# A change to a kernel

A Trainium2 kernel in Tile. Each change is traced through the code before it is run; then its result is given, and at the end why.

## The inputs

From the reference program:

~~~python
D_MODEL = 2048
BATCH = 1
SEQ = 256
DEPTH = 1
CHUNK = 64
D_MIX = D_MODEL
D_MLSTM = D_MIX // 2
MLSTM_HEADS = 4
MLSTM_HEAD_DIM = D_MLSTM // MLSTM_HEADS
D_RGLRU = D_MIX - D_MLSTM
RG_BLOCKS = 8
RG_BLOCK_DIM = D_RGLRU // RG_BLOCKS
CONV_WIDTH = 4
RG_C = 8.0
D_FF = 5632
FFN_WEIGHT = 0.5
ALPHA = float((2 * DEPTH) ** 0.25)
BETA = float((8 * DEPTH) ** -0.25)
LN_EPS = 1e-5
N_SUBLAYERS = 3
IN_COLS = 4 * D_MLSTM + 2 * MLSTM_HEADS + 2 * D_RGLRU
kernel_name = "hybrid_mlstm_rglru_macaron_block"
_drawn_inputs = setup_inputs
def setup_inputs(seed: int = 0) -> dict:
    key = jax.random.key(seed)
    ks = jax.random.split(key, 24)
    nrm = jax.random.normal
    f32 = jnp.float32
    x = nrm(ks[0], (BATCH, SEQ, D_MODEL), f32)
    c = nrm(ks[1], (BATCH, D_MODEL), f32)
    w_ada = nrm(ks[2], (DEPTH, D_MODEL, N_SUBLAYERS * 3 * D_MODEL), f32) * D_MODEL ** -0.5
    b_ada = 0.01 * nrm(ks[3], (DEPTH, N_SUBLAYERS * 3 * D_MODEL), f32)
    ffn1_w13 = nrm(ks[4], (DEPTH, D_MODEL, 2 * D_FF), f32) * D_MODEL ** -0.5
    ffn1_w2 = nrm(ks[5], (DEPTH, D_FF, D_MODEL), f32) * (D_FF ** -0.5 * BETA)
    w_in = nrm(ks[6], (DEPTH, D_MODEL, IN_COLS), f32) * D_MODEL ** -0.5
    f_start = 4 * D_MLSTM + MLSTM_HEADS
    b_in = 0.01 * nrm(ks[7], (DEPTH, IN_COLS), f32)
    b_in = b_in.at[:, f_start:f_start + MLSTM_HEADS].add(
        jnp.linspace(3.0, 6.0, MLSTM_HEADS, dtype=f32))
    mlstm_norm_g = 1.0 + 0.02 * nrm(ks[8], (DEPTH, MLSTM_HEADS, MLSTM_HEAD_DIM), f32)
    rg_conv_w = nrm(ks[9], (DEPTH, CONV_WIDTH, D_RGLRU), f32) * CONV_WIDTH ** -0.5
    rg_conv_b = 0.01 * nrm(ks[10], (DEPTH, D_RGLRU), f32)
    rg_wa = nrm(ks[11], (DEPTH, RG_BLOCKS, RG_BLOCK_DIM, RG_BLOCK_DIM), f32) * RG_BLOCK_DIM ** -0.5
    rg_ba = 0.01 * nrm(ks[12], (DEPTH, D_RGLRU), f32)
    rg_wx = nrm(ks[13], (DEPTH, RG_BLOCKS, RG_BLOCK_DIM, RG_BLOCK_DIM), f32) * RG_BLOCK_DIM ** -0.5
    rg_bx = 0.01 * nrm(ks[14], (DEPTH, D_RGLRU), f32)
    a_pow = jax.random.uniform(ks[15], (DEPTH, D_RGLRU), f32, 0.9, 0.999)
    p = a_pow ** (1.0 / RG_C)
    rg_lambda = jnp.log(p) - jnp.log1p(-p)
    w_out = nrm(ks[16], (DEPTH, D_MIX, D_MODEL), f32) * (D_MIX ** -0.5 * BETA)
    ffn2_w13 = nrm(ks[17], (DEPTH, D_MODEL, 2 * D_FF), f32) * D_MODEL ** -0.5
    ffn2_w2 = nrm(ks[18], (DEPTH, D_FF, D_MODEL), f32) * (D_FF ** -0.5 * BETA)
    ln_g = 1.0 + 0.02 * nrm(ks[19], (DEPTH, N_SUBLAYERS, D_MODEL), f32)
    ln_b = 0.01 * nrm(ks[20], (DEPTH, N_SUBLAYERS, D_MODEL), f32)
    return {"x": x, "c": c, "w_ada": w_ada, "b_ada": b_ada,
            "ffn1_w13": ffn1_w13, "ffn1_w2": ffn1_w2,
            "w_in": w_in, "b_in": b_in, "mlstm_norm_g": mlstm_norm_g,
            "rg_conv_w": rg_conv_w, "rg_conv_b": rg_conv_b,
            "rg_wa": rg_wa, "rg_ba": rg_ba, "rg_wx": rg_wx, "rg_bx": rg_bx,
            "rg_lambda": rg_lambda, "w_out": w_out,
            "ffn2_w13": ffn2_w13, "ffn2_w2": ffn2_w2,
            "ln_g": ln_g, "ln_b": ln_b}
def setup_inputs(seed=0):
    import zlib
    import numpy as np
    out = dict(_drawn_inputs(seed))
    spreads = {}
    factors = {'b_ada': 4.294,
     'mlstm_norm_g': 8.0,
     'rg_conv_b': 8.0,
     'rg_ba': 8.0,
     'rg_bx': 8.0,
     'ln_b': 2.912}
    for name, (base, spread) in spreads.items():
        noise = np.random.default_rng([zlib.crc32(name.encode()), seed]).standard_normal(out[name].shape)
        drawn = base * np.exp(spread * noise) if base else spread * noise
        out[name] = __import__('jax').numpy.asarray(drawn.astype(out[name].dtype))
    for name, factor in factors.items():
        out[name] = (out[name] * factor).astype(out[name].dtype)
    return out
~~~

## The kernel

This version passes the check below. Parts that the changes do not touch are left out, as marked.

~~~python
from contextlib import ExitStack, contextmanager
from itertools import chain
import numpy as np
import concourse.bass as bass
import concourse.tile as tile
from concourse import mybir
from concourse._compat import with_exitstack
from concourse.masks import make_identity
F32 = mybir.dt.float32
F32R = mybir.dt.float32r
AF = mybir.ActivationFunctionType
ALU = mybir.AluOpType
P = 128
D = 2048
S = 256
KT = D // P
NT = S // P
DFF = 5632
NFF = DFF // P
H = 4
DH = 256
CW = 4
RG_C = 8.0
ALPHA = float(2.0 ** 0.25)
EPS = 1e-5
GRP = 8
STAGES = (2, 3, 3, 4, 4)
RAMP = 24
EARLY = (0, 1, 2)
RAMP_RATE = (1.0, 0.67, 0.89, 0.67, 0.6)
FFN1_RATE = 0.6
MIX_RATE = 0.55
FFN2_RATE = 0.3
MOD_ACT = (3, 2)
SLOT = 2176
AFF = 1536
NORM_DVE = 1024
@with_exitstack
def block_kernel(ctx: ExitStack, tc: tile.TileContext, a: dict, out: bass.AP):
    nc = tc.nc
    cst = ctx.enter_context(tc.tile_pool(name="cst", bufs=1))
    big = ctx.enter_context(tc.tile_pool(name="big", bufs=1))
    wp = ctx.enter_context(tc.tile_pool(name="wp", bufs=1))
    psp = ctx.enter_context(tc.tile_pool(name="psp", bufs=8, space=bass.MemoryType.PSUM))
    sm = ctx.enter_context(tc.tile_pool(name="sm", bufs=4))
    ph = ctx.enter_context(tc.tile_pool(name="ph", bufs=1))
    def slot(name, dtype=F32):
        return ph.tile([P, SLOT], dtype, tag="slot", bufs=6, name=name)
    def spare():
        return [slot(w, F32R)[:, 0:2048] for w in ("sh", "sl")]
    def bank(name):
        return psp.tile([P, 512], F32, tag="ps", name=name)
    def raw_tile(name):
        return wp.tile([P, 2048], F32, tag="raw", bufs=4, name=name)
    credit = [0.0, 0.0]
    fine = [False]
    def load(src, name, into=None):
        tick()
        raw = raw_tile("r" + name)
        nc.sync.dma_start(raw, src)
        return raw, name, into
    def split(tile, act, low):
        raw, name, into = tile
        hi, lo = into() if into else [wp.tile([P, 2048], F32R, tag=w, bufs=3, name=w[0] + name) for w in ("hi", "lo")]
        step = 512 if fine[0] else 2048
        cols = [slice(c, c + step) for c in range(0, 2048, step)]
        for w in cols:
            act.copy(cut(hi, w), like(raw[:, w], hi))
        for w in cols:
            low.tensor_sub(cut(lo, w), like(raw[:, w], lo), cut(hi, w).bitcast(F32))
        return hi, lo
    def load_w(src, name, into=None):
        return split(load(src, name, into), nc.scalar, nc.vector)
    def cut(t, w):
        return t[:, w] if len(t.shape) == 2 else t[:, w.start // P:w.stop // P, :]
    def like(ap, t):
        return ap if len(t.shape) == 2 else ap.rearrange("p (a b) -> p a b", b=P)
    class Pinned:
        def __init__(self, engine):
            self.engine = engine
            self.last = None
        def __getattr__(self, op):
            def issue(*args, **kw):
                self.last = getattr(self.engine, op)(*args, **kw)
                tc.keep_in_program_order(self.last)
                return self.last
            return issue
    V, A, G, T = (Pinned(e) for e in (nc.vector, nc.scalar, nc.gpsimd, nc.tensor))
    @contextmanager
    def behind():
        with ExitStack() as stack:
            for e in (V, A, G):
                stack.enter_context(tc.issue_after(e.last.ins))
            yield
    ident = cst.tile([P, P], F32, name="ident")
    make_identity(nc, ident)
    mhalf = cst.tile([P, 1], F32, name="mhalf")
    nc.gpsimd.memset(mhalf, -0.5)
    def rows_of(ps, col):
        for k in range(4):
            nc.tensor.matmul(ps[:, k * P:(k + 1) * P], col[:, k:k + 1].to_broadcast([P, P]), ident,
                             start=True, stop=True)
    scb = big.tile([P, D], F32, name="scb")
    sc = cst.tile([P, KT], F32, name="sc")
    nc.scalar.dma_start(sc, a["c"])
    nc.scalar.activation(sc, sc, AF.Silu)
    for n in range(4):
        ps = bank(f"pc{n}")
        rows_of(ps, sc[:, 4 * n:4 * n + 4])
        nc.scalar.copy(scb[:, n * 512:(n + 1) * 512], ps)
    x = big.tile([P, NT, D], F32, name="x")
    u2 = big.tile([P, KT, 2, S], F32R, name="u2")
    uh, ul = u2[:, :, 0, :], u2[:, :, 1, :]
    badac = cst.tile([P, 3, 3, KT], F32, name="badac")
    adac = cst.tile([P, 3, 3, KT], F32, name="adac")
    modc = adac[:, :, 0:2, :]
    gate = big.tile([P, D], F32, name="gate")
    todo = list(enumerate(_ada_tiles()))
    def ada_tile():
        i, (s, j, kt) = todo.pop(0)
        raw = raw_tile(f"ada{i}")
        nc.sync.dma_start(raw, a["w_ada"][i])
        nc.vector.tensor_tensor_reduce(raw, raw, scb, 1.0, badac[:, s, j, kt:kt + 1], ALU.mult, ALU.add,
                                       adac[:, s, j, kt:kt + 1])
    def ada_until(s, j, kt):
        while any(key == (s, j, kt) for _, key in todo):
            ada_tile()
    def tick():
        credit[0] += credit[1]
        while todo and credit[0] >= 1.0:
            credit[0] -= 1.0
            ada_tile()
    def gate_rows(s, weight):
        for n in range(4):
            ps = bank(f"adag{s}{n}")
            rows_of(ps, adac[:, s, 2, 4 * n:4 * n + 4])
            nc.scalar.mul(gate[:, n * 512:(n + 1) * 512], ps, weight)
    def rstd_of(var, name):
        v = sm.tile([P, 1], F32, tag="ve", name="ve" + name)
        nc.gpsimd.tensor_scalar_add(v, var, EPS)
        r = sm.tile([P, 1], F32, tag="rs", name="rs" + name)
        nc.gpsimd.tensor_tensor(r, v, mhalf, op=ALU.pow)
        return r
    def stats_of(src, name):
        st = sm.tile([P, 4, 6], F32, tag="st", name="st" + name)
        for n in range(4):
            nc.vector.bn_stats(st[:, n, :], src[:, n * 512:(n + 1) * 512])
        return st
    def aggr(st, name):
        mv = sm.tile([P, 2], F32, tag="mv", name="mv" + name)
        nc.vector.bn_aggr(mv, st.rearrange("p a b -> p (a b)"))
        return mv, rstd_of(mv[:, 1:2], name)
    def moments(st, nm):
        mv, r = aggr(st, nm)
        b = sm.tile([P, 1], F32, tag="nb", name="nb" + nm)
        nc.scalar.mul(b, mv[:, 0:1], -1.0)
        nc.scalar.activation(b, b, AF.Copy, scale=r)
        return mv, r, b
    def normed(st, t, n, nm, on_vector=0):
        mv, r, b = moments(st, nm)
        for k in range(0, D, 512):
            c = slice(k, k + 512)
            if k < on_vector:
                nc.vector.tensor_scalar(n[:, c], x[:, t, c], mv[:, 0:1], r, op0=ALU.subtract, op1=ALU.mult)
            else:
                nc.scalar.activation(n[:, c], x[:, t, c], AF.Identity, bias=b, scale=r)
    def modulate(s, ns, k0, k):
        for kt in range(k0, k0 + k, 2):
            w = min(2, k0 + k - kt)
            ps = bank(f"tu{s}_{kt}")
            for j in range(w):
                for t in range(NT):
                    nc.tensor.transpose(ps[:, j * S + t * P:j * S + (t + 1) * P],
                                        ns[t][:, (kt + j) * P:(kt + j + 1) * P], ident)
            u = sm.tile([P, 2, S], F32, tag="u", bufs=2, name=f"u{s}_{kt}")
            for j in range(w):
                nc.scalar.activation(u[:, j, :], ps[:, j * S:(j + 1) * S], AF.Identity,
                                     bias=modc[:, s, 0, kt + j:kt + j + 1],
                                     scale=modc[:, s, 1, kt + j:kt + j + 1])
            nc.scalar.copy(uh[:, kt:kt + w, :], u[:, 0:w, :])
            nc.vector.tensor_sub(ul[:, kt:kt + w, :], u[:, 0:w, :], uh[:, kt:kt + w, :].bitcast(F32))
    def ln_rows(s):
        gb = []
        for w in ("ln_g", "ln_b"):
            r = raw_tile(f"{w}{s}")
            nc.sync.dma_start(r, a[w][s:s + 1, :].to_broadcast([P, D]))
            gb.append(r)
        return gb
    def stat_w(ps, hl, w0=0, k0=0, k=KT, first=True, last=True):
        hi, lo = hl
        for j in range(k):
            w = slice(w0 + j * P, w0 + (j + 1) * P)
            st = first and j == 0
            sp = last and j == k - 1
            nc.tensor.matmul(ps, hi[:, w], uh[:, k0 + j, :], start=st, stop=False)
            nc.tensor.matmul(ps, hi[:, w], ul[:, k0 + j, :], start=False, stop=False)
            nc.tensor.matmul(ps, lo[:, w], uh[:, k0 + j, :], start=False, stop=sp)
    def stat_u(ps, hl):
        hi, lo = hl
        for k in range(KT):
            w = slice(k * P, (k + 1) * P)
            nc.tensor.matmul(ps, hi[:, w], u2[:, k].rearrange("p w b -> p (w b)"), start=k == 0, stop=False)
            nc.tensor.matmul(ps[:, 0:S], lo[:, w], uh[:, k, :], start=False, stop=k == KT - 1)
    def mov_t(ps, hl, acth, actl, k0, t, first, last):
        hi, lo = hl
        tk = slice(t * P, (t + 1) * P)
        for j in range(4):
            w = slice(j * 512, (j + 1) * 512)
            o = like(ps, hi)
            nc.tensor.matmul(o, acth[:, k0 + j, tk], cut(hi, w), start=first and j == 0, stop=False)
            nc.tensor.matmul(o, acth[:, k0 + j, tk], cut(lo, w), start=False, stop=False)
            mm = nc.tensor.matmul(o, actl[:, k0 + j, tk], cut(hi, w), start=False, stop=last and j == 3)
        return mm
    pend = []
    def later(tiles, work):
        pend.append([tiles, work])
    def tile_done(mm):
        for p in pend:
            p[0] -= 1
        while pend and pend[0][0] <= 0:
            with tc.issue_after(mm.ins):
                pend.pop(0)[1]()
    def flush():
        while pend:
            pend.pop(0)[1]()
    def mov_w(pss, hl, acth, actl, k0, first, last):
        for t in range(NT):
            mm = mov_t(pss[t], hl, acth, actl, k0, t, first, last)
        tile_done(mm)
    def half(t):
        return lambda: [u[:, :, t * P:(t + 1) * P] for u in (uh, ul)]
    def rows(k):
        return lambda: [u2[:, i:i + 4].rearrange("p a w b -> p (a w b)") for i in (k, k + 4)]
    def residual(s, t, n, y, sts):
        c = slice(n * 512, (n + 1) * 512)
        g = sm.tile([P, 512], F32, tag="gy", bufs=2, name=f"gy{s}{t}{n}")
        nc.vector.tensor_mul(g, y, gate[:, c])
        (nc.gpsimd if sts else nc.vector).tensor_add(x[:, t, c], x[:, t, c], g)
        if sts:
            nc.vector.bn_stats(sts[t][:, n, :], x[:, t, c])
    def scale_x():
        for t in range(NT):
            A.mul(x[:, t, :], x[:, t, :], ALPHA)
    def rstd_in_order(var, nm, sign=1.0):
        v = sm.tile([P, 1], F32, tag="ve", name="ve" + nm)
        G.tensor_scalar(v, var, sign, EPS, op0=ALU.mult, op1=ALU.add)
        r = sm.tile([P, 1], F32, tag="rs", name="rs" + nm)
        G.tensor_tensor(r, v, mhalf, op=ALU.pow)
        return r
    def boundary(s, ps, hls, order, mm, sts, following):
# ... lines 251 to 256 left out
        if following:
            late = [k for k in range(4) if k not in ready]
            fw.update((k, load(tiles[k], f"{nm}{k}")) for k in late)
            sbt = sm.tile([P, 2], F32, tag="sb", bufs=1, name=f"sb{s}")
            sb, sbs = sbt[:, 0:1], sbt[:, 1:2]
        def products(t):
            for n in order[t]:
                if (t, n) not in ps:
                    ps[t, n] = bank(f"tl{s}{t}{n}")
                mm(ps[t, n], t, n)
        def take(t, n):
            gy = sm.tile([P, 512], F32, tag="gy", bufs=2, name=f"gy{s}{t}{n}")
            V.tensor_mul(gy, ps[t, n], gate[:, cs[n]])
            yield
            V.tensor_add(x[:, t, cs[n]], x[:, t, cs[n]], gy)
            yield
            V.bn_stats(sts[t][:, n, :], x[:, t, cs[n]])
            yield
        def norm(t):
            mv = sm.tile([P, 2], F32, tag="mv", name=f"mvp{s}{t}")
            V.bn_aggr(mv, sts[t].rearrange("p a b -> p (a b)"))
            r = rstd_in_order(mv[:, 1:2], f"p{s}{t}")
            sq = sm.tile([P, 2, 4], F32, tag="sq", bufs=2, name=f"sq{s}{t}")
            for c in cs:
                V.scalar_tensor_tensor(x[:, t, c], x[:, t, c], mv[:, 0:1], g[:, c], op0=ALU.subtract, op1=ALU.mult)
                yield
            for n, c in enumerate(cs):
                if following:
                    V.scalar_tensor_tensor(x[:, t, c], x[:, t, c], r, b[:, c], op0=ALU.mult, op1=ALU.add,
                                           accum_out=sq[:, 0, n:n + 1])
                    junk = sm.tile([P, 512], F32, tag="u", bufs=2, name=f"junk{s}{t}{n}")
                    A.activation(junk, x[:, t, c], AF.Square, bias=sbs, scale=D ** -0.5,
                                 accum_out=sq[:, 1, n:n + 1])
                else:
                    V.scalar_tensor_tensor(x[:, t, c], x[:, t, c], r, b[:, c], op0=ALU.mult, op1=ALU.add)
                    nc.sync.dma_start(out[t * P:(t + 1) * P, c], x[:, t, c])
                yield
            if following:
                tot = sm.tile([P, 4], F32, tag="tot", bufs=2, name=f"tot{s}{t}")
                V.tensor_reduce(tot[:, 0:2], sq, op=ALU.add, axis=mybir.AxisListType.X)
                V.tensor_scalar(tot[:, 2:3], tot[:, 0:1], 1.0 / D, sb, op0=ALU.mult, op1=ALU.add)
                V.scalar_tensor_tensor(tot[:, 3:4], tot[:, 2:3], tot[:, 2:3], tot[:, 1:2], op0=ALU.mult,
                                       op1=ALU.subtract)
                r = rstd_in_order(tot[:, 3:4], f"n{s}{t}", -1.0)
                nm_ = sm.tile([P, 2], F32, tag="nb", name=f"nbn{s}{t}")
                A.activation(nm_[:, 0:1], tot[:, 2:3], AF.Identity, bias=sb, scale=-1.0)
                A.activation(nm_[:, 1:2], nm_[:, 0:1], AF.Copy, scale=r)
                mrb[t] = nm_[:, 0:1], r, nm_[:, 1:2]
                yield
        def n_of(t, n, k):
            m, r, nb = mrb[t]
            if k == 0:
                V.tensor_scalar(n[:, cs[k]], x[:, t, cs[k]], m, r, op0=ALU.add, op1=ALU.mult)
            else:
                A.activation(n[:, cs[k]], x[:, t, cs[k]], AF.Identity, bias=nb, scale=r)
        def turned(t, n, k):
            pt = bank(f"tu{s}{t}_{k}")
            for j in range(4):
                T.transpose(pt[:, j * P:(j + 1) * P], n[:, (4 * k + j) * P:(4 * k + j + 1) * P], ident)
            return pt
        def u_of(t, pt, k, u=None):
            whole = u is not None
            if not whole:
                u = sm.tile([P, 4, P], F32, tag="u", bufs=2, name=f"u{s}{t}_{k}")
            for j in range(4):
                h, m = (modc[:, s + 1, i, 4 * k + j:4 * k + j + 1] for i in range(2))
                A.activation(u[:, j, :], pt[:, j * P:(j + 1) * P], AF.Identity, bias=h, scale=m)
            if not whole:
                split_u(t, u, k)
        def split_u(t, u, k):
            tk = slice(t * P, (t + 1) * P)
            A.copy(uh[:, 4 * k:4 * k + 4, tk], u)
            V.tensor_sub(ul[:, 4 * k:4 * k + 4, tk], u, uh[:, 4 * k:4 * k + 4, tk].bitcast(F32))
        def whole_t(ps, raw, u, last):
            for j in range(4):
                nc.tensor.matmul(ps, u[:, j, :], raw[:, cs[j]], start=False, stop=last and j == 3)
        def takes(t, ns):
            for n in ns:
                yield from take(t, n)
        def run(steps, m=100):
            for _ in range(m):
                if next(steps, steps) is steps:
                    return
        mrb, pss = {}, []
# ... lines 341 to 367 left out
        pt = {}
        pt[0] = turned(0, n0, 0)
        pt[1] = turned(0, n0, 1)
        def first(k):
            if k in late:
                whole_t(ps0, fw[k][0], un[k], k == 3)
            else:
                mov_t(ps0, fw[k], uh, ul, k * 4, 0, k == 0, k == 3)
        for k in range(4):
            run(other, 4)
            u_of(0, pt[k], k, un.get(k))
            if k < 2:
                n_of(0, n0, k + 2)
            if k:
                first(k - 1)
            if k < 2:
                pt[k + 2] = turned(0, n0, k + 2)
        run(other)
        n_of(1, n1, 0)
        n_of(1, n1, 1)
        pt[0] = turned(1, n1, 0)
        first(3)
        pt[1] = turned(1, n1, 1)
        rest = list(late)
        for k in range(4):
            u_of(1, pt[k], k)
            if k < 2:
                n_of(1, n1, k + 2)
# ... lines 396 to 400 left out
            if k < 2:
                pt[k + 2] = turned(1, n1, k + 2)
        for k in late:
            split_u(0, un[k], k)
        mov_t(ps1, fw[3], uh, ul, 12, 1, False, True)
        fine[0] = False
        nxt.append(pss)
    def new_stats(s):
        return [sm.tile([P, 4, 6], F32, tag="sts", bufs=2, name=f"sts{s}{t}") for t in range(NT)]
    def ffn(s, w13, w2, start, following=None):
        yacc = [slot(f"yacc{t}")[:, 0:D] for t in range(NT)]
        groups = [list(range(g, min(g + GRP, NFF))) for g in range(0, NFF, GRP)]
        hts = {}
        evac = []
        b0 = RAMP // 4 if start else 0
        sts = new_stats(s)
        def new_h(gi):
            hts[gi] = [slot(f"{w}{gi}", F32R)[:, 0:GRP * S].rearrange("p (a b) -> p a b", a=GRP) for w in ("hth", "htl")]
        def rows_block(b, pg=None):
            i = 8 * (b - b0)
            if pg is None:
                pg = [bank(f"fg{s}{b}{t}") for t in range(NT)]
                for k in range(4):
                    mov_w(pg, load_w(w13[i + k], f"fg{s}_{b}{k}"), uh, ul, k * 4, k == 0, k == 3)
            pv = [bank(f"fv{s}{b}{t}") for t in range(NT)]
            for k in range(4):
                mov_w(pv, load_w(w13[i + 4 + k], f"fv{s}_{b}{k}"), uh, ul, k * 4, k == 0, k == 3)
            if 4 * b // GRP not in hts:
                new_h(4 * b // GRP)
            gated(b, pg, pv)
        def gated(b, g, v):
            hth, htl = hts[4 * b // GRP]
            i = 4 * b % GRP
            sgs = []
            for t in range(NT):
                sg = sm.tile([P, 512], F32, tag="u", bufs=2, name=f"sg{s}{b}{t}")
                nc.scalar.activation(sg, g[t], AF.Silu)
                nc.vector.tensor_mul(sg, sg, v[t])
                sgs.append(sg)
            def turn():
                for t in range(NT):
                    tk = slice(t * P, (t + 1) * P)
                    ps = bank(f"th{b}{t}")
                    for j in range(4):
                        nc.tensor.transpose(ps[:, j * P:(j + 1) * P], sgs[t][:, j * P:(j + 1) * P], ident)
                    ps = ps.rearrange("p (a b) -> p a b", a=4)
                    nc.scalar.copy(hth[:, i:i + 4, tk], ps)
                    nc.vector.tensor_sub(htl[:, i:i + 4, tk], ps, hth[:, i:i + 4, tk].bitcast(F32))
            later(2, turn)
        units = RAMP // 2
        room = [r[:, 512 * i:512 * (i + 1)] for r in (*yacc, gate) for i in range(4)]
        room += [x[:, i // 4, 512 * (i % 4):512 * (i % 4 + 1)] for i in range(8)]
        part = [None, None] + [room[2 * i:2 * i + 2] for i in range(units - 2)]
        def ramp(ns):
            kept = {}
            n_w = k0 = 0
            ns, rest = ns()
            for st, k in enumerate(STAGES):
                credit[:] = 0.0, RAMP_RATE[st]
                first, last = st == 0, st == len(STAGES) - 1
                if last:
                    new_h(0)
                    new_h(1)
                held = {}
                hls = {}
                def tile_of(i):
                    nonlocal n_w
                    if i not in hls:
                        hls[i] = load_w(a["w13_r"][n_w], f"ra{n_w}")
                        n_w += 1
                    return hls[i]
                def banks(q):
                    if q < 2:
                        if first:
                            kept[q] = [bank(f"kp{q}{t}") for t in range(NT)]
                        return kept[q]
                    return [bank(f"rp{st}_{q}{t}") for t in range(NT)]
                def products(q, pss, j0, nj):
                    a0, a1 = j0 == 0, j0 + nj == k
                    if q in kept:
                        a0, a1 = a0 and first, a1 and last
                    for j in range(j0, j0 + nj):
                        tile_of((q * k + j) // 4)
                    for t in range(NT):
                        tk = slice(t * P, (t + 1) * P)
                        for j in range(j0, j0 + nj):
                            hi, lo = tile_of((q * k + j) // 4)
                            w = slice((q * k + j) % 4 * 512, (q * k + j) % 4 * 512 + 512)
                            nc.tensor.matmul(pss[t], uh[:, k0 + j, tk], hi[:, w], start=a0 and j == j0, stop=False)
                            nc.tensor.matmul(pss[t], uh[:, k0 + j, tk], lo[:, w], start=False, stop=False)
                            mm = nc.tensor.matmul(pss[t], ul[:, k0 + j, tk], hi[:, w], start=False,
                                                  stop=a1 and j == j0 + nj - 1)
                    return mm
                if first:
                    ada_until(0, 1, 0)
                    fine[0] = True
                    tile_of(0)
                    fine[0] = False
# ... lines 499 to 504 left out
                    ada_until(0, 1, 1)
                    modulate(0, ns, 1, 1)
                for q in range(units):
                    if q == units - 2 and not last:
                        k1 = k0 + k
                        ada_until(0, 1, k1 + STAGES[st + 1] - 1)
                        modulate(0, ns, k1, STAGES[st + 1])
                    if q in held:
                        pss = held[q]
                        mm = products(q, pss, 1, k - 1)
                    else:
                        pss = banks(q)
                        mm = products(q, pss, 0, k)
                    tile_done(mm)
                    if q not in kept:
                        for ps, p in zip(pss, part[q]):
                            if first:
                                nc.scalar.copy(p, ps)
                            else:
                                nc.vector.tensor_add(p, p, ps)
                    if last and q % 2 and q < 8:
                        gated(q // 2, *(kept.get(i) or part[i] for i in (q - 1, q)))
                k0 += k
        def g1(gi):
            grp = groups[gi]
            if start and gi == 2:
                new_h(gi)
                gated(4, part[8], part[9])
                later(4, lambda: (gated(5, part[10], part[11]), fetch()))
                return
            for b in range(grp[0] // 4, grp[-1] // 4 + 1):
                if b or start:
                    rows_block(b)
        def fetch():
            if True:
                with tc.issue_after(evac[-1].ins):
                    nc.scalar.dma_start(bq, a["b_s"])
                    nc.scalar.dma_start(rgp, a["rgp"])
                for t in range(NT):
                    nc.scalar.dma_start(x[:, t, :], a["x"][t * P:(t + 1) * P, :])
                scale_x()
        def g2(gi):
            grp = groups[gi]
            hth, htl = hts[gi]
            nk = len(grp) // 4
            for n in range(4):
                c = slice(n * 512, (n + 1) * 512)
                pss = [bank(f"py{gi}_{n}_{t}") for t in range(NT)]
                for k in range(nk):
                    kg = grp[0] // 4 + k
                    mov_w(pss, load_w(w2[kg * 4 + n], f"w2{s}_{kg}_{n}"), hth, htl, k * 4,
                          k == 0, k == nk - 1)
                for t in range(NT):
                    if gi == 0:
                        evac.append(nc.scalar.copy(yacc[t][:, c], pss[t]))
                    else:
                        nc.vector.tensor_add(yacc[t][:, c], yacc[t][:, c], pss[t])
        ps_last = {}
        def g2_kept(gi):
            hth, htl = hts[gi]
            for n in range(4):
                for t in range(NT):
                    ps_last[t, n] = bank(f"tl{s}{t}{n}")
                for k in range(2):
                    hl = load_w(w2[(2 * gi + k) * 4 + n], f"w2{s}_{2 * gi + k}_{n}")
                    mov_w([ps_last[t, n] for t in range(NT)], hl, hth, htl, k * 4, k == 0, False)
        done = 0
        if start is not None:
            ramp(start)
            credit[:] = 0.0, FFN1_RATE
            done = 2
            g2(0)
            flush()
        else:
            pg = nxt.pop()
            credit[:] = -2.0, FFN2_RATE
            rows_block(0, pg)
        for gi in range(done, len(groups)):
            g1(gi)
            if gi == 2 and not start:
                scale_x()
            if gi == len(groups) - 2:
                ada_until(s, 2, KT - 1)
                gate_rows(s, 0.5)
            if gi == len(groups) - 1:
                g2_kept(gi - 1)
            elif gi:
                g2(gi - 1)
                if gi == len(groups) - 2:
                    credit[:] = 0.0, 0.0
                    for t in range(NT):
                        for n in range(4):
                            residual(s, t, n, yacc[t][:, n * 512:(n + 1) * 512], None)
        if following:
            ada_until(s + 1, 1, KT - 1)
        hth, htl = hts[len(groups) - 1]
        credit[:] = 0.0, 0.0
        fine[0] = True
        hls = [load_w(w2[(NFF // 4 - 1) * 4 + n], f"w2{s}l{n}", (spare, half(0), half(1), None)[n]) for n in range(4)]
        boundary(s, ps_last, hls, ((0, 1, 2, 3), (3, 0, 1, 2)),
                 lambda ps, t, n: mov_t(ps, hls[n], hth, htl, 0, t, False, True), sts, following)
    def log1p_exp_neg(dst, src, z, q):
        nc.vector.scalar_tensor_tensor(z, src, -1.0, src, op0=ALU.mult, op1=ALU.max)
        nc.scalar.activation(z, z, AF.Exp, scale=-1.0)
        nc.vector.tensor_scalar_add(q, z, 2.0)
        nc.vector.reciprocal(q, q)
        nc.vector.tensor_mul(z, z, q)
        nc.vector.tensor_mul(q, z, z)
        nc.vector.tensor_scalar_mul(dst, q, 1.0 / 17)
        for k in (15, 13, 11, 9, 7, 5, 3):
            nc.vector.scalar_tensor_tensor(dst, dst, 1.0 / k, q, op0=ALU.add, op1=ALU.mult)
        nc.vector.scalar_tensor_tensor(dst, dst, 1.0, z, op0=ALU.add, op1=ALU.mult)
        nc.vector.tensor_scalar_mul(dst, dst, 2.0)
    bq = cst.tile([P, 33], F32, name="bq")
    rgp = cst.tile([P, 8, 8], F32, name="rgp")
    spt = cst.tile([P, 5, 8], F32, name="spt")
    sp8, nsp8 = spt[:, 0, :], spt[:, 1, :]
    def softplus_lambda():
        lam = rgp[:, 7, :]
        log1p_exp_neg(sp8, lam, spt[:, 2, :], spt[:, 3, :])
        nc.vector.tensor_scalar(spt[:, 4, :], lam, -1.0, 0.0, op0=ALU.mult, op1=ALU.max)
        nc.vector.tensor_add(sp8, sp8, spt[:, 4, :])
        nc.vector.tensor_scalar_mul(sp8, sp8, RG_C)
        nc.vector.tensor_scalar_mul(nsp8, sp8, -1.0)
    def mixer(following):
        s = 1
        def v8(tile):
            return tile[:, 0:8 * S].rearrange("p (a b) -> p a b", a=8)
        def causal():
            nc.gpsimd.memset(msk, 0.0)
            nc.gpsimd.affine_select(out=msk, in_=msk, compare_op=ALU.is_ge, fill=-1e30, base=0,
                                    pattern=[[1, S]], channel_multiplier=-1)
        def proj(i0, n, dst, after=None):
            for i in range(n):
                ps = bank(f"pj{i0 + i}")
                stat_u(ps, load_w(a["w_s"][i0 + i], f"s{i0 + i}"))
                nc.scalar.activation(dst[:, i, -S:], ps[:, 0:S], AF.Identity, bias=bq[:, i0 + i:i0 + i + 1])
                nc.vector.tensor_add(dst[:, i, -S:], dst[:, i, -S:], ps[:, S:])
                if after and i in after:
                    after[i]()
        def brow(src, c, name):
            r = sm.tile([P, 512], F32, tag="gy", bufs=2, name=name)
            nc.scalar.dma_start(r, src[:, c].to_broadcast([P, 512]))
            return r
        for n in range(2):
            c = slice(n * 512, (n + 1) * 512)
            w = [a["w_vo"][8 + n * 4 + k] for k in range(4)]
            if n == 0:
                pss = nxt.pop()
                credit[:] = -2.0, MIX_RATE
                og = slot("og")[:, 0:2048].rearrange("p (t d) -> p t d", t=NT)
            else:
                pss = [bank(f"po{n}{t}") for t in range(NT)]
                for k in range(4):
# ... lines 659 to 669 left out
        ig, fg, lf, z4, q4 = [ggt[0:4, i * S:(i + 1) * S] for i in range(5)]
# ... lines 671 to 677 left out
        gcol = sm.tile([P, 64], F32, tag="gcol", bufs=1, name="gcol")[:, 0:8]
        emc = sm.tile([P, 8], F32, tag="emc", bufs=1, name="emc")
        def gates():
            nc.scalar.activation(ig, pif[0:4, :S], AF.Identity, bias=bq[0:4, 0:1])
            nc.scalar.activation(fg, pif[32:36, :S], AF.Identity, bias=bq[32:36, 0:1])
            log1p_exp_neg(lf, fg, z4, q4)
            nc.vector.scalar_tensor_tensor(lf, fg, 0.0, lf, op0=ALU.min, op1=ALU.subtract)
            nc.vector.tensor_tensor_scan(fc, ones, lf, 0.0, op0=ALU.mult, op1=ALU.add)
            nc.vector.tensor_sub(gs, ig, fc)
            nc.vector.tensor_tensor_scan(mx, ones, gs, 0.0, op0=ALU.mult, op1=ALU.max)
            nc.vector.tensor_scalar_mul(nmx, mx, -1.0)
            nc.vector.tensor_add(mt, fc, mx)
        def gate_cols():
            pcol = bank("pcol")
            for t in range(NT):
                T.transpose(pcol[:, t * 4:t * 4 + 4], gs[:, t * P:(t + 1) * P], ident[0:4, 0:4])
                T.transpose(pcol[:, 8 + t * 4:12 + t * 4], mt[:, t * P:(t + 1) * P], ident[0:4, 0:4])
            nc.vector.tensor_copy(gcol, pcol[:, 0:8])
            nc.scalar.activation(emc, pcol[:, 8:16], AF.Exp, scale=-1.0)
# ... lines 697 to 700 left out
        def conv():
            for n in range(8):
                nc.vector.tensor_scalar(xc[:, n, :], xr[:, n, 0:S], rgp[:, 0, n:n + 1], rgp[:, 4, n:n + 1],
                                        op0=ALU.mult, op1=ALU.add)
                for tap in range(1, CW):
                    nc.vector.scalar_tensor_tensor(xc[:, n, :], xr[:, n, tap:tap + S], rgp[:, tap, n:n + 1],
                                                   xc[:, n, :], op0=ALU.mult, op1=ALU.add)
        def rg_gates():
            wax = raw_tile("wax").rearrange("p (a b) -> p a b", a=16)
            nc.sync.dma_start(wax, a["wax"])
            for n in range(8):
                pr = bank(f"pr{n}")
                nc.tensor.matmul(pr[:, 0:S], wax[:, n, :], xc[:, n, :], start=True, stop=True)
                nc.tensor.matmul(pr[:, S:], wax[:, 8 + n, :], xc[:, n, :], start=True, stop=True)
                nc.scalar.activation(rr[:, n, :], pr[:, 0:S], AF.Sigmoid, bias=rgp[:, 5, n:n + 1])
                nc.scalar.activation(ii[:, n, :], pr[:, S:], AF.Sigmoid, bias=rgp[:, 6, n:n + 1])
        def recurrence():
            for n in range(0, 8, 2):
# ... lines 719 to 723 left out
                sq = sm.tile([P, 2, S], F32, tag="u", bufs=2, name=f"sq{n}")
# ... lines 725 to 731 left out
        def rg_out():
            for n in range(0, 8, 2):
                b = slice(n, n + 2)
                t2 = sm.tile([P, 2, S], F32, tag="u", bufs=2, name=f"t2{n}")
                nc.vector.tensor_mul(t2, gg[:, b, :], gg[:, b, :])
                nc.vector.tensor_scalar(t2, t2, 0.044715, 1.0, op0=ALU.mult, op1=ALU.add)
                nc.vector.tensor_mul(t2, t2, gg[:, b, :])
                nc.scalar.activation(t2, t2, AF.Tanh, scale=float(np.sqrt(2.0 / np.pi)))
                nc.vector.scalar_tensor_tensor(t2, t2, 1.0, gg[:, b, :], op0=ALU.add, op1=ALU.mult)
                nc.vector.scalar_tensor_tensor(t2, t2, 0.5, hr[:, b, :], op0=ALU.mult, op1=ALU.mult)
                nc.scalar.copy(rh[:, b, :], t2)
                nc.vector.tensor_sub(rl[:, b, :], t2, rh[:, b, :].bitcast(F32))
# ... lines 744 to 783 left out
        def head_out(h, dw):
            for t in range(NT):
# ... lines 786 to 790 left out
                rd = sm.tile([P, 1], F32, tag="rd", name="rd" + nm)
# ... lines 792 to 795 left out
                st = sm.tile([P, 6], F32, tag="hst", name="hst" + nm)
                nc.vector.bn_stats(st, pn[:, 0:DH])
                mv = sm.tile([P, 2], F32, tag="hmv", name="hmv" + nm)
                nc.vector.bn_aggr(mv, st)
                ve = sm.tile([P, 1], F32, tag="hve", name="hve" + nm)
                nc.vector.tensor_scalar(ve, mv[:, 1:2], rd, rd, op0=ALU.mult, op1=ALU.mult)
                r = rstd_of(ve, "h" + nm)
                nc.vector.tensor_mul(r, r, rd)
                c = slice(h * DH, (h + 1) * DH)
                nc.vector.tensor_scalar(pn[:, 0:DH], pn[:, 0:DH], mv[:, 0:1], r, op0=ALU.subtract, op1=ALU.mult)
                nc.vector.tensor_mul(og[:, t, c], og[:, t, c], pn[:, 0:DH])
        def head_split(h):
            pt = bank(f"pt{h}")
            for j in range(2):
                for t in range(NT):
                    nc.tensor.transpose(pt[:, j * S + t * P:j * S + (t + 1) * P],
                                        og[:, t, h * DH + j * P:h * DH + (j + 1) * P], ident)
            pt = pt.rearrange("p (a b) -> p a b", a=2)
            dh = uh[:, 2 * h:2 * h + 2, :]
            nc.scalar.copy(dh, pt)
            nc.vector.tensor_sub(ul[:, 2 * h:2 * h + 2, :], pt, dh.bitcast(F32))
        sts = new_stats(s)
        pss = {}
        def out_tile(n, k, first, last):
            if first:
                pss[n] = [bank(f"pw{n}{t}") for t in range(NT)]
            ah, al = (uh, ul) if k < 2 else (rh, rl)
            mov_w(pss[n], load_w(a["w_out"][k * 4 + n], f"wo{n}{k}"), ah, al, k % 2 * 4, first, last)
            if last:
                for t in range(NT):
                    residual(s, t, n, pss[n][t], sts)
        dws = {}
        for h in range(H):
            qt_ = sm.tile([P, 2, S], F32, tag="u", bufs=2, name=f"qt{h}")
# ... lines 830 to 834 left out
            qts = qt_
        out_tile(0, 2, True, False)
        head_out(H - 2, dws[H - 2])
        dws[H - 1] = head(H - 1, qts)
        out_tile(0, 3, False, False)
        head_out(H - 1, dws[H - 1])
        out_tile(1, 2, True, False)
        for h in range(H):
            head_split(h)
        out_tile(1, 3, False, False)
        for n in range(2):
            out_tile(n, 0, False, False)
            out_tile(n, 1, False, True)
        for i, k in enumerate((2, 3, 0, 1)):
            out_tile(2, k, i == 0, i == 3)
        ada_until(2, 1, KT - 1)
        credit[:] = 0.0, 0.0
        fine[0] = True
        order = ((2, 3, 0, 1), (2, 0, 3, 1))
        hls = {k: load_w(a["w_out"][k * 4 + 3], f"wo3{k}", {1: rows(8), 3: spare}.get(k)) for k in order[0]}
        def last(ps, t, n):
            for i, k in enumerate(order[t]):
                ah, al = (uh, ul) if k < 2 else (rh, rl)
                mov_t(ps, hls[k], ah, al, k % 2 * 4, t, i == 0, i == 3)
        boundary(s, {}, hls, ((3,), (3,)), last, sts, following)
    def start():
        for t in range(NT):
            for c in range(0, D, 1024):
                nc.sync.dma_start(x[:, t, c:c + 1024], a["x"][t * P:(t + 1) * P, c:c + 1024])
        nc.scalar.dma_start(badac.rearrange("p a b c -> p (a b c)"), a["b_ada"])
        nc.vector.tensor_scalar_add(badac[:, :, 1, :], badac[:, :, 1, :], 1.0)
        n0 = [slot(f"n0{t}")[:, 0:D] for t in range(NT)]
        mom = [moments(stats_of(x[:, t, :], f"x{t}"), f"x{t}") for t in range(NT)]
        def norm(c):
            for t in range(NT):
                mv, r, b = mom[t]
                nc.scalar.activation(n0[t][:, c], x[:, t, c], AF.Identity, bias=b, scale=r)
        norm(slice(0, STAGES[0] * P))
        return n0, lambda: norm(slice(STAGES[0] * P, D))
    nxt = []
    ffn(0, a["w13_1"], a["w2_1"], start, (a["w_vo"][8:12], "o0", (0, 2, 1), (2,)))
    softplus_lambda()
    mixer((a["w13_2"][0:4], "fg", (0, 1), (1,)))
    ffn(2, a["w13_2"], a["w2_2"], None)
def _ada_tiles():
    out = [(0, j, kt) for kt in range(KT) for j in range(2)] + [(0, 2, kt) for kt in range(KT)]
    out += [(1, j, kt) for kt in range(KT) for j in range(2)] + [(1, 2, kt) for kt in range(KT)]
    out += [(2, j, kt) for kt in range(KT) for j in range(2)] + [(2, 2, kt) for kt in range(KT)]
    return out
def _cols(w):
    k, n = w.shape
    return np.ascontiguousarray(w.reshape(k // P, P, n // P, P).transpose(2, 1, 0, 3)).reshape(n // P, P, k)
def _rows(w):
    k, n = w.shape
    return np.ascontiguousarray(w.reshape(k // 512, 4, P, n // 512, 512).transpose(0, 3, 2, 1, 4)).reshape(
        k // 512, n // 512, P, 2048)
def _chan(v):
    return np.ascontiguousarray(v.reshape(-1, P).T)
def _layout(x, c, w_ada, b_ada, ffn1_w13, ffn1_w2, w_in, b_in, mlstm_norm_g, rg_conv_w, rg_conv_b, rg_wa, rg_ba,
            rg_wx, rg_bx, rg_lambda, w_out, ffn2_w13, ffn2_w2, ln_g, ln_b):
    o = {}
    o["x"] = np.ascontiguousarray(x[0])
    o["c"] = _chan(c[0])
    w = w_ada[0].reshape(D, 3, 3, KT, P).transpose(1, 2, 3, 4, 0)
    o["w_ada"] = np.stack([w[t] for t in _ada_tiles()])
    o["b_ada"] = _chan(b_ada[0])
    for i, (w13, w2) in enumerate(((ffn1_w13, ffn1_w2), (ffn2_w13, ffn2_w2)), 1):
        o[f"w13_{i}"] = np.concatenate([
            _rows(np.ascontiguousarray(w13[0][:, c + v:c + v + 512])).reshape(-1, P, 2048)
            for c in range(RAMP * P if i == 1 else 0, DFF, 512) for v in (0, DFF)])
        o[f"w2_{i}"] = _rows(w2[0]).reshape(-1, P, 2048)
    w = ffn1_w13[0].reshape(KT, P, 2, DFF // 512, 512)[:, :, :, :RAMP // 4]
    k0, tiles = 0, []
    for k in STAGES:
        t = w[k0:k0 + k].transpose(3, 2, 0, 1, 4).reshape(RAMP * k // 8, 4, P, 512)
        tiles.append(t.transpose(0, 2, 1, 3).reshape(-1, P, 2048))
        k0 += k
    o["w13_r"] = np.concatenate(tiles)
# ... lines 913 to 915 left out
    for j in range(2):
        wif[:, 32 * j:32 * j + 4] = w[:, 4096 + 4 * j:4100 + 4 * j]
        bif[32 * j:32 * j + 4] = b[4096 + 4 * j:4100 + 4 * j]
    order = [slice(4104, 5128), slice(5128, 6152), slice(1024, 2048), slice(0, 1024)]
    o["w_s"] = np.concatenate([_cols(wif)] + [_cols(np.ascontiguousarray(w[:, r])) for r in order])
    o["b_s"] = _chan(np.concatenate([bif] + [b[r] for r in order]))
    o["w_vo"] = np.concatenate([
        _rows(np.ascontiguousarray(w[:, r])).transpose(1, 0, 2, 3).reshape(8, P, 2048)
        for r in (slice(2048, 3072), slice(3072, 4096))])
    o["b_vo"] = np.ascontiguousarray(b[2048:4096].reshape(1, 2048))
    o["mng"] = np.ascontiguousarray(mlstm_norm_g[0].reshape(1, 1024))
    o["rgp"] = np.ascontiguousarray(np.stack(
        [_chan(rg_conv_w[0, t]) for t in range(CW)] +
        [_chan(r[0]) for r in (rg_conv_b, rg_ba, rg_bx, rg_lambda)], 1))
# ... lines 930 to 934 left out
def kernel(**inputs):
    import concourse.bacc as _bacc
    from concourse.bass_utils import run_bass_kernel_spmd as _run
    arrays = {f"in_{k}": v for k, v in _layout(**{k: np.asarray(v) for k, v in inputs.items()}).items()}
    nc = _bacc.Bacc("TRN2", target_bir_lowering=False, num_devices=1)
    aps = {k[3:]: nc.dram_tensor(k, v.shape, mybir.dt.from_np(v.dtype), kind="ExternalInput").ap()
           for k, v in arrays.items()}
    o = nc.dram_tensor("out_dram", (S, D), F32, kind="ExternalOutput").ap()
    with tile.TileContext(nc, schedule_with_timeline_sim=True) as tc:
        block_kernel(tc, aps, o)
    r = _run(nc, [arrays], core_ids=[0])
    return np.asarray(r.results[0]["out_dram"]).reshape(1, S, D)
~~~

## The check

Each version is built for the chip and then run in the instruction-level simulator with its race detector on. The run must end, and the outputs must be finite and agree with the reference within bounds. A version can fail by a data race, a semaphore race, a deadlock, NaN or inf, wrong values, a read of memory that it has not written, or a refusal by the build. The simulator fills memory that was never written with NaN and refuses most reads of bytes that still belong to an earlier tile. Tile gives a tile its slot at its first write; tiles of one tag take their slots in the order in which the code first writes them, while other ready work may be reordered; a deadlock over slots is found when the kernel is built.

## Change 1, to the kernel above

~~~diff
--- before.py
+++ after.py
@@ -24,10 +24,10 @@
 ALPHA = float(2.0 ** 0.25)
 EPS = 1e-5
 GRP = 8
-STAGES = (2, 3, 3, 4, 4)
-RAMP = 24
+STAGES = (2, 4, 5, 5)
+RAMP = 32
 EARLY = (0, 1, 2)
-RAMP_RATE = (1.0, 0.67, 0.89, 0.67, 0.6)
+RAMP_RATE = (1.0, 0.63, 0.6, 0.6)
 FFN1_RATE = 0.6
 MIX_RATE = 0.55
 FFN2_RATE = 0.3
@@ -44,6 +44,7 @@
     psp = ctx.enter_context(tc.tile_pool(name="psp", bufs=8, space=bass.MemoryType.PSUM))
     sm = ctx.enter_context(tc.tile_pool(name="sm", bufs=4))
     ph = ctx.enter_context(tc.tile_pool(name="ph", bufs=1))
+    dram = ctx.enter_context(tc.tile_pool(name="dram", bufs=1, space=bass.MemoryType.DRAM))
     def slot(name, dtype=F32):
         return ph.tile([P, SLOT], dtype, tag="slot", bufs=6, name=name)
     def spare():
@@ -98,8 +99,7 @@
     nc.gpsimd.memset(mhalf, -0.5)
     def rows_of(ps, col):
         for k in range(4):
-            nc.tensor.matmul(ps[:, k * P:(k + 1) * P], col[:, k:k + 1].to_broadcast([P, P]), ident,
-                             start=True, stop=True)
+            nc.tensor.transpose(ps[:, k * P:(k + 1) * P], col[:, k:k + 1].to_broadcast([P, P]), ident)
     scb = big.tile([P, D], F32, name="scb")
     sc = cst.tile([P, KT], F32, name="sc")
     nc.scalar.dma_start(sc, a["c"])
@@ -131,10 +131,13 @@
             credit[0] -= 1.0
             ada_tile()
     def gate_rows(s, weight):
-        for n in range(4):
-            ps = bank(f"adag{s}{n}")
-            rows_of(ps, adac[:, s, 2, 4 * n:4 * n + 4])
-            nc.scalar.mul(gate[:, n * 512:(n + 1) * 512], ps, weight)
+        pt = bank(f"adag{s}")
+        nc.tensor.transpose(pt[0:KT, 0:P], adac[:, s, 2, :], ident)
+        row = sm.tile([KT, P], F32, tag="grow", bufs=1, name=f"grow{s}")
+        nc.scalar.mul(row, pt[0:KT, 0:P], weight)
+        line = dram.tile([1, D], F32, name=f"line{s}")
+        nc.gpsimd.dma_start(line.rearrange("o (k p) -> (o k) p", p=P), row)
+        nc.gpsimd.dma_start(gate, line.to_broadcast([P, D]))
     def rstd_of(var, name):
         v = sm.tile([P, 1], F32, tag="ve", name="ve" + name)
         nc.gpsimd.tensor_scalar_add(v, var, EPS)
@@ -428,39 +431,46 @@
             if 4 * b // GRP not in hts:
                 new_h(4 * b // GRP)
             gated(b, pg, pv)
-        def gated(b, g, v):
+        def gated(b, g, v, fresh=None):
+            sg = []
+            for t in range(NT):
+                w = sm.tile([P, 512], F32, tag="u", bufs=2, name=f"sg{s}{b}{t}")
+                nc.scalar.activation(w, g[t], AF.Silu)
+                nc.vector.tensor_mul(w, w, v[t])
+                sg.append(w)
+            later(2, lambda: turn(b, sg, fresh))
+        def turn(b, sg, fresh=None):
+            if fresh is not None:
+                new_h(fresh)
             hth, htl = hts[4 * b // GRP]
             i = 4 * b % GRP
-            sgs = []
             for t in range(NT):
-                sg = sm.tile([P, 512], F32, tag="u", bufs=2, name=f"sg{s}{b}{t}")
-                nc.scalar.activation(sg, g[t], AF.Silu)
-                nc.vector.tensor_mul(sg, sg, v[t])
-                sgs.append(sg)
-            def turn():
-                for t in range(NT):
-                    tk = slice(t * P, (t + 1) * P)
-                    ps = bank(f"th{b}{t}")
-                    for j in range(4):
-                        nc.tensor.transpose(ps[:, j * P:(j + 1) * P], sgs[t][:, j * P:(j + 1) * P], ident)
-                    ps = ps.rearrange("p (a b) -> p a b", a=4)
-                    nc.scalar.copy(hth[:, i:i + 4, tk], ps)
-                    nc.vector.tensor_sub(htl[:, i:i + 4, tk], ps, hth[:, i:i + 4, tk].bitcast(F32))
-            later(2, turn)
+                tk = slice(t * P, (t + 1) * P)
+                ps = bank(f"th{b}{t}")
+                for j in range(4):
+                    nc.tensor.transpose(ps[:, j * P:(j + 1) * P], sg[t][:, j * P:(j + 1) * P], ident)
+                ps = ps.rearrange("p (a b) -> p a b", a=4)
+                nc.scalar.copy(hth[:, i:i + 4, tk], ps)
+                nc.vector.tensor_sub(htl[:, i:i + 4, tk], ps, hth[:, i:i + 4, tk].bitcast(F32))
         units = RAMP // 2
-        room = [r[:, 512 * i:512 * (i + 1)] for r in (*yacc, gate) for i in range(4)]
-        room += [x[:, i // 4, 512 * (i % 4):512 * (i % 4 + 1)] for i in range(8)]
-        part = [None, None] + [room[2 * i:2 * i + 2] for i in range(units - 2)]
+        blocks = RAMP // 4
+        room, sgs = {}, {}
+        def rooms():
+            extra = [slot(f"extra{i}")[:, 0:D] for i in range(2)]
+            homes = [None, extra[0], extra[1], yacc[0], gate, yacc[1], x[:, 0, :], x[:, 1, :]]
+            for b in range(1, blocks):
+                q4 = [homes[b][:, 512 * i:512 * (i + 1)] for i in range(4)]
+                room[2 * b], room[2 * b + 1] = q4[0:2], q4[2:4]
         def ramp(ns):
             kept = {}
             n_w = k0 = 0
             ns, rest = ns()
+            rooms()
             for st, k in enumerate(STAGES):
                 credit[:] = 0.0, RAMP_RATE[st]
                 first, last = st == 0, st == len(STAGES) - 1
                 if last:
                     new_h(0)
-                    new_h(1)
                 held = {}
                 hls = {}
                 def tile_of(i):
@@ -517,32 +527,44 @@
                         mm = products(q, pss, 0, k)
                     tile_done(mm)
                     if q not in kept:
-                        for ps, p in zip(pss, part[q]):
+                        for ps, p in zip(pss, room[q]):
                             if first:
                                 nc.scalar.copy(p, ps)
                             else:
                                 nc.vector.tensor_add(p, p, ps)
-                    if last and q % 2 and q < 8:
-                        gated(q // 2, *(kept.get(i) or part[i] for i in (q - 1, q)))
+                    if last and q % 2:
+                        b = q // 2
+                        g, v = (kept.get(i) or room[i] for i in (q - 1, q))
+                        if b == 2:
+                            gated(b, g, v, fresh=1)
+                        elif b < 4:
+                            gated(b, g, v)
+                        else:
+                            sgs[b] = room[9] if b == 5 else g
+                            for t in range(NT):
+                                nc.scalar.activation(sgs[b][t], g[t], AF.Silu)
+                                nc.vector.tensor_mul(sgs[b][t], sgs[b][t], v[t])
                 k0 += k
         def g1(gi):
             grp = groups[gi]
-            if start and gi == 2:
+            if start and gi in (2, 3):
                 new_h(gi)
-                gated(4, part[8], part[9])
-                later(4, lambda: (gated(5, part[10], part[11]), fetch()))
+                b = 2 * gi
+                later(1, lambda: turn(b, sgs[b]))
+                later(3, lambda: turn(b + 1, sgs[b + 1]))
+                if gi == 3:
+                    later(3, fetch)
                 return
             for b in range(grp[0] // 4, grp[-1] // 4 + 1):
                 if b or start:
                     rows_block(b)
         def fetch():
-            if True:
-                with tc.issue_after(evac[-1].ins):
-                    nc.scalar.dma_start(bq, a["b_s"])
-                    nc.scalar.dma_start(rgp, a["rgp"])
-                for t in range(NT):
-                    nc.scalar.dma_start(x[:, t, :], a["x"][t * P:(t + 1) * P, :])
-                scale_x()
+            with tc.issue_after(evac[-1].ins):
+                nc.scalar.dma_start(bq, a["b_s"])
+                nc.scalar.dma_start(rgp, a["rgp"])
+            for t in range(NT):
+                nc.scalar.dma_start(x[:, t, :], a["x"][t * P:(t + 1) * P, :])
+            scale_x()
         def g2(gi):
             grp = groups[gi]
             hth, htl = hts[gi]
@@ -591,7 +613,6 @@
             elif gi:
                 g2(gi - 1)
                 if gi == len(groups) - 2:
-                    credit[:] = 0.0, 0.0
                     for t in range(NT):
                         for n in range(4):
                             residual(s, t, n, yacc[t][:, n * 512:(n + 1) * 512], None)
@@ -858,6 +879,7 @@
                 mov_t(ps, hls[k], ah, al, k % 2 * 4, t, i == 0, i == 3)
         boundary(s, {}, hls, ((3,), (3,)), last, sts, following)
     def start():
+        ada_tile()
         for t in range(NT):
             for c in range(0, D, 1024):
                 nc.sync.dma_start(x[:, t, c:c + 1024], a["x"][t * P:(t + 1) * P, c:c + 1024])
~~~

### Trace

1. The hunks, in order.
 - Constants: `STAGES` becomes (2, 4, 5, 5), `RAMP` 32, `RAMP_RATE` four entries. These set the unit count, the `w13_r` and `w13_1` tiles, and `b0`.
 - A `dram` pool with `bufs=1`.
 - `rows_of`: matmul against `ident` becomes `nc.tensor.transpose`; PSUM tag `ps`.
 - `gate_rows`: one transpose of `adac[:, s, 2, :]`, a `row` tile (tag `grow`), a DRAM `line`, two gpsimd DMAs, the second into `gate`.
 - `gated`/`turn` split, with `fresh` calling `new_h`; `rooms()` adds two tiles of tag `slot`; homes also in `yacc`, `gate`, `x`.
 - The last stage of `ramp`: blocks 4 to 7 keep their products in `sgs`.
 - `g1` for groups 2 and 3 uses `turn`; `fetch` moves to group 3.
 - `ffn`: `credit[:] = 0.0, 0.0` removed at group `len(groups) - 2`.
 - `start()`: a new `ada_tile()` in front of the `x` loads; it touches `raw`, `scb`, `badac`, `adac`.

2. Constants. The stages sum to 2+4+5+5 = 16 = KT. `units` is 16. Tiles read per stage are 16·k/4: 8, 16, 20, 20, so 64. `_layout` reshapes to `RAMP * k // 8` = 8, 16, 20, 20, the same. Unit q covers rows q·k to q·k+k−1: with k = 5, q = 0 uses tiles 0 and 1, q = 7 (35 to 39) tiles 8 and 9, q = 15 (75 to 79) tiles 18 and 19. At most two tiles are live, against `bufs=3` for `hi` and `lo`. `b0` = 8, and `w13_1` starts at column 4096 = 8·512, so `rows_block(8)` reads index 0 and block 10 reads up to 23 of 24 tiles. `modulate(0, ns, 6, 5)` steps 6, 8, 10 with w = 2, 2, 1; from 11 it steps 11, 13, 15 with w = 2, 2, 1. The counts agree.

3. `rows_of`. The Trainium skill (TensorE, PE-mode transpose) gives `out = in.T @ identity`, which is the same product as the removed matmul with the broadcast column as stationary operand. The output is fp32 in PSUM. The values are unchanged.

4. `gate_rows`. [128, 16] transposes into `pt[0:KT, 0:P]`, 16 partitions by 512 bytes, inside a bank. ScalarE reads it into SBUF `row`, so no DMA touches PSUM. Could the second DMA read `line` before the first lands? `line` is a pool tile, written by the first and read by the second, and Tile places the wait on that dependency. Element k·128+p of `line` is `row[k, p]`, which matches the layout that `adac` holds. `gate` is read as `sgs[4]` and `sgs[5]` only by turns traced in group 2, before this call in group 4.

5. Space, in bytes per partition, from printed tiles: `big` 65536, `wp` 81920, `ph` 6·8704 = 52224, `cst` about 2336, `u` and `gy` 8192, and small `sm` tags about 2048, so 212256. `grow` adds 512, giving 212768 against about 208 KiB. The printed tiles fit, by a small margin. Left-out lines of `boundary`, `mixer` and `head` may hold more tiles, so the total cannot be finished. This stays a possible refusal, not a shown one.

6. Slots, six of tag `slot`. First writes: `n00`, `n01`, then in stage 0 `extra0` (q = 2), `extra1` (q = 4), `yacc0` (q = 6), `yacc1` (q = 10). All six are in use. `ns` is last read by `modulate` at q = 14 of stage 2, so `hth0` and `htl0` get slots in stage 3. In stage 3, `gated(0)` follows q = 1 and its turn comes at q = 3; `gated(1)` at q = 3 turns at q = 5; `gated(2)` at q = 5 turns at q = 7. `extra0` is last read by `gated(1)` and `extra1` by `gated(2)`, both before `new_h(1)` in `turn(2)`. `hth2`/`htl2` follow the end of `g2(0)`. No cycle shows. The `u` tiles alternate too: each `turn` is traced in `tile_done`, before the next `gated`.

7. `sgs`. Block 5 writes `room[9]`, the second half of `gate`, which was block 4's `v`. That multiply is traced at q = 9 and block 5's Silu at q = 11, so the overwrite is ordered behind it. Blocks 6 and 7 live in `x[:, 0, :]` and `x[:, 1, :]`. In group 3, pend holds turn(6) at 1, turn(7) at 3 and `fetch` at 3, in that order, so `x` is reloaded after both turns. `evac` has entries from `g2(0)`.

8. The removed credit reset lets `tick` issue further `ada_tile` calls during group 5. They take `raw` tiles through the ordinary rotation, and the reset just before `hls` remains. That only moves work.

9. `start()`. The new first line is `ada_tile()`. Its `todo.pop(0)` returns i = 0 with (s, j, kt) = (0, 0, 0), from `_ada_tiles`. It then loads `raw` and issues `nc.vector.tensor_tensor_reduce(raw, raw, scb, 1.0, badac[:, s, j, kt:kt + 1], ...)`, which reads `badac[:, 0, 0, 0:1]`. Who has written that column by then?
 - `scb` is complete: the loop with `nc.scalar.copy(scb[...], ps)` stands above.
 - `badac` is only declared above, by `cst.tile([P, 3, 3, KT], ...)`. Its fill is `nc.scalar.dma_start(badac.rearrange(...), a["b_ada"])`, which stands in `start()` itself, after the new call and after the four `x` loads.

10. Could an earlier write exist in a left-out part? Between the declaration and `ffn(0, ...)` the executed calls run in order: `ffn` builds `yacc` and `sts`, enters `ramp(start)`, which sets `ns, rest = ns()` and so calls `start`. All of these lines are printed, and the first omitted `ramp` lines come after `ns()`. Before the change no `ada_tile` ran this early: `credit` starts at zero, no `load` had been called, and the first `ada_until` follows `start()`.

11. Could scheduling rescue the read? Tile derives dependencies from the order in which the code makes the accesses. With the read first and the DMA second, the pair is write-after-read, so the DMA is held until the read is done. The wrong order is enforced on every schedule. `badac` also has no slot at that moment, since a tile gets one at its first write, so the read names memory the kernel has not written. If it were let through, the NaN fill would be the reduction's start value and enter `adac[:, 0, 0, 0]`, the shift of the first channel tile.

12. Weighing. Steps 2 to 4 and 6 to 8 close; step 5 leaves a possible shortage of space that printed lines do not show. Step 9 is certain and sits at the start of the kernel. The forecast is a failure by a read of the unwritten `badac` column, with NaN as the next-likeliest report of the same fault.

Verdict before the run: it reads memory that it has not written, or goes out of bounds (chance of passing: 4 in 100).

### Result

The version read memory that it had not written, or went out of bounds.

~~~text
RuntimeError: Attempt to read data for sbuf tensor badac_112 (id: 12) accessed memory that's uninitialized
~~~

## Trying a fix

Step 9 found this fault: `badac_112` is the tile whose only fill, the `a["b_ada"]` DMA in `start()`, stands behind the new `ada_tile()`. The fill has to precede that call, which can stay in front of the `x` loads.

~~~diff
--- before.py
+++ after.py
@@ -880,9 +880,9 @@
         boundary(s, {}, hls, ((3,), (3,)), last, sts, following)
     def start():
+        nc.scalar.dma_start(badac.rearrange("p a b c -> p (a b c)"), a["b_ada"])
         ada_tile()
         for t in range(NT):
             for c in range(0, D, 1024):
                 nc.sync.dma_start(x[:, t, c:c + 1024], a["x"][t * P:(t + 1) * P, c:c + 1024])
-        nc.scalar.dma_start(badac.rearrange("p a b c -> p (a b c)"), a["b_ada"])
         nc.vector.tensor_scalar_add(badac[:, :, 1, :], badac[:, :, 1, :], 1.0)
         n0 = [slot(f"n0{t}")[:, 0:D] for t in range(NT)]
~~~

The DMA now writes all of `badac` before the reduction reads `badac[:, 0, 0, 0:1]`, so Tile orders the read behind it. The later add of 1.0 touches only the columns with j = 1, and every reader of those still follows it. No tile or byte is added. What remains is a second fault that the early stop hid, in the `sgs` homes or the DRAM `line`; the trace of those closes, so a pass is likely. Chance of passing: 87 in 100.

The patched version passed the check.

The pass confirms the order of DMA, first `ada_tile()` and `x` loads in the simulator; the patched version was not run on a chip. The patch cures the fault: Tile now holds the reduction behind the fill. It gives up no part of the change; the small `b_ada` DMA now merely stands ahead of the first ada tile. The other hunks passed together, none tested alone.

## Why change 1 failed

The rule comes from the code and the message: a tile column must be written, earlier in the traced order, before an instruction reads it, since Tile derives its waits from that order.

In the earlier passing kernel `start()` held no `ada_tile()`, and no `load` ran ahead of the fill, so `tick()` was not called and made none.

A chip would be harmed too (not run): the reduction would start from leftover SBUF bytes and put a wrong shift into `adac[:, 0, 0, 0:1]`, which `modulate` uses as `modc` bias.

The trace in hindsight. Step 9 decided it by asking who writes `badac[:, 0, 0, 0:1]` before the first tile; step 11 added why no schedule could repair the order, and its NaN remark was not run.

The byte sum of step 5 recounts to 212768 against about 208 KiB, and it left open whether unprinted tiles exceed the space. The patched version keeps `grow` and every other hunk, so its build settles that doubt. Its pass also supports the closings of steps 2 to 4 and 6 to 8, in the simulator only. Steps 5 and 6 touch left-out lines, and step 5 said so; the finding rests on printed ones.

To carry over. When a change moves the first call of a helper ahead of a setup block, list each operand the helper reads, its small start-value and bias columns included, and find the line that fills each one above the new call.
